# A change to a kernel

A Trainium2 kernel in raw Bass. Each change is traced through the code before it is run; then its result is given, and at the end why.

## The inputs

From the reference program:

~~~python
D_MODEL = 2048
BATCH = 1
SEQ = 256
DEPTH = 1
HEAD_DIM = 64
Q_CHUNK = 128
A_CONFIGS = ((128, 1), (512, 4), (2048, 16))
N_A_GROUPS = len(A_CONFIGS)
A_HEADS_PER_GROUP = 4
A_HEADS = N_A_GROUPS * A_HEADS_PER_GROUP
A_BLOCK = 128
B_HEADS = 8
MOBA_BLOCK = 256
MOBA_TOPK = 3
C_KV_HEADS = 3
C_GROUP = 4
C_HEADS = C_KV_HEADS * C_GROUP
CMP_STRIDE = 16
CMP_LEN = 2 * CMP_STRIDE
CMP_HIDDEN = 128
SLC_BLOCK = 64
SLC_TOPN = 16
WIN = 512
FORCE_SCORE = 1e9
N_HEADS = A_HEADS + B_HEADS + C_HEADS
MIX_WIDTH = N_HEADS * HEAD_DIM
A_WIDTH = 3 * A_HEADS * HEAD_DIM
B_WIDTH = 3 * B_HEADS * HEAD_DIM
C_Q_WIDTH = C_HEADS * HEAD_DIM
C_KV_WIDTH = 6 * C_KV_HEADS * HEAD_DIM
C_GATE_WIDTH = 3 * C_HEADS
IN_WIDTH = A_WIDTH + B_WIDTH + C_Q_WIDTH + C_KV_WIDTH + C_GATE_WIDTH
D_FF = 5632
CONV_WIDTH = 3
N_BUCKETS = 32
T5_MAX_DIST = 2048
EPS = 1e-6
NEG = -1e30
Q_SCALE = HEAD_DIM ** -0.5
PLE_DIM = 256
RMS_EPS = 1e-6
N_HEADS_2 = 16
QK_NOPE_DIM = 128
QK_ROPE_DIM = 64
Q_BLOCK = 128
def setup_inputs(seed=0):
    out = dict(first_inputs(seed))
    for name, value in second_inputs(seed + 1).items():
        if name != "x":
            out[name + "_2"] = value
    return out
def setup_inputs(seed=0):
    import zlib
    import numpy as np
    out = dict(_drawn_inputs(seed))
    spreads = {}
    factors = {'b_gate_2': 8.0,
     'q_norm_2': 4.885,
     'kv_norm_2': 3.661,
     'b_rg_a_2': 64.0,
     'b_rg_x_2': 63.598,
     'ple_norm_2': 25.015,
     'conv_b_2': 5.594,
     'ffn_norm_2': 2.708}
    for name, (base, spread) in spreads.items():
        noise = np.random.default_rng([zlib.crc32(name.encode()), seed]).standard_normal(out[name].shape)
        drawn = base * np.exp(spread * noise) if base else spread * noise
        out[name] = __import__('jax').numpy.asarray(drawn.astype(out[name].dtype))
    for name, factor in factors.items():
        out[name] = (out[name] * factor).astype(out[name].dtype)
    return out
~~~

## The kernel

This version passes the check below. Parts that the changes do not touch are left out, as marked.

~~~python
import concourse.bass as bass
from concourse import mybir
from contextlib import ExitStack
S = 256
# ... lines 5 to 17 stand in the diff
        out[name] = (at, at + n)
        at += n
    return out, at
VOFF, NVEC = offsets(VEC)
COFF, NCST = offsets(CST)
class Engine:
    def __init__(self, sem):
        self.sem, self.q, self.n, self.seen = sem, [], 0, {}
    def __call__(self, fn, waits=(), sig=True):
        self.q.append((self.fresh(waits), fn, (self.sem, 1) if sig else None))
        self.n += 1 if sig else 0
        return (self.sem, self.n) if sig else None
    def dma(self, fn, chan, waits=()):
        chan.n += 16
        self.q.append((self.fresh(waits), fn, (chan.sem, 16)))
        return (chan.sem, chan.n)
    def wait(self, waits):
        self.q.append((self.fresh(waits), None, None))
    def fresh(self, waits):
        out = []
        for t in waits:
            if t is not None and self.seen.get(id(t[0]), 0) < t[1]:
                self.seen[id(t[0])] = t[1]
                out.append(t)
        return out
    def last(self):
        return (self.sem, self.n) if self.n else None
    def play(self, eng):
        for waits, fn, inc in self.q:
            for sem, val in waits:
                eng.wait_ge(sem, val)
            if fn is not None:
                ins = fn(eng)
                if inc is not None:
                    ins.then_inc(*inc)
class Chan:
    def __init__(self, sem):
        self.sem, self.n = sem, 0
class Buf:
    def __init__(self, ap, chan=None):
        self.ap, self.chan, self.free, self.busy = ap, chan, [], False
class Ring:
    def __init__(self, bufs):
        self.bufs, self.i = bufs, 0
    def next(self):
        b = self.bufs[self.i % len(self.bufs)]
        self.i += 1
        return b
def program(nc, D, out):
    fp32, f32r = mybir.dt.float32, mybir.dt.float32r
    u32, i32 = mybir.dt.uint32, mybir.dt.int32
# ... lines 69 to 74 left out
    XT = tiled(keep("XT", 16 * S))
    HH, HL = tiled(keep("HH", 16 * S, f32r)), tiled(keep("HL", 16 * S, f32r))
    raw_sb = keep("raw", NRAW * COLS)
    sph, spl = keep("sph", NSPL * COLS, f32r), keep("spl", NSPL * COLS, f32r)
    vec, cst, ones, nrm = keep("vec", NVEC), keep("cst", NCST), keep("ones", 128), keep("nrm", 3 * S)
    banks = [base.enter_context(nc.psum_tensor(f"ps{i}", [128, 512], fp32)) for i in range(8)]
    sems = {}
    def sem(name):
        if name not in sems:
            sems[name] = base.enter_context(nc.semaphore(name))
        return sems[name]
    def walk(plan, run):
        P, A, V, G, SP = (Engine(sem(f"s_{n}")) for n in ("pe", "act", "dve", "pool", "sp"))
        raw = Ring([Buf(raw_sb[:, i * COLS:(i + 1) * COLS], Chan(sem(f"s_w{i}"))) for i in range(NRAW)])
        spr = Ring([Buf((sph[:, i * COLS:(i + 1) * COLS], spl[:, i * COLS:(i + 1) * COLS]))
                    for i in range(NSPL)])
        bank = [Buf(b[:, :]) for b in banks]
        PP, PS, PT, PO = Ring(bank[0:2]), Ring(bank[2:4]), Ring(bank[4:6]), Ring(bank[6:8])
        names = [0]
        def share(pp, sc, pt):
            for ring, a, b in ((PP, 0, pp), (PS, pp, pp + sc), (PT, pp + sc, pp + sc + pt), (PO, pp + sc + pt, 8)):
                ring.bufs, ring.i = bank[a:b], 0
# ... lines 97 to 99 left out
        def cc(name):
            a, b = COFF[name]
            return cst[:, a:b]
        def allocator(stack):
            def alloc(cols, dt=fp32):
                names[0] += 1
                t = stack.enter_context(nc.sbuf_tensor(f"t{run}_{names[0]}", [128, cols], dt))
                return t[:, :]
            return alloc
        def tiles(ap):
            return ap.rearrange("p (k t) -> p k t", t=S)
# ... lines 111 to 115 left out
        def mm(o, l, r, start, stop, waits=(), sig=False):
            return P(lambda e: e.matmul(o, lhsT=l, rhs=r, start=start, stop=stop), waits, sig)
        def tr(o, i, waits=(), sig=False):
            idn = cc("ident")
            return P(lambda e: e.transpose(o, i, idn), waits, sig)
        def act(o, i, f, waits=(), **kw):
            return A(lambda e: e.activation(o, i, f, **kw), waits)
        def tt(o, a, b, op, waits=()):
            return V(lambda e: e.tensor_tensor(o, a, b, op), waits)
        def ts(o, a, s1, s2, op0, op1=None, waits=()):
            if op1 is None:
                return V(lambda e: e.tensor_scalar(o, a, s1, None, op0), waits)
            return V(lambda e: e.tensor_scalar(o, a, s1, s2, op0, op1), waits)
        def stt(o, a, s, b, op0, op1, waits=()):
            return V(lambda e: e.scalar_tensor_tensor(out=o, in0=a, scalar=s, in1=b, op0=op0, op1=op1), waits)
        def red(o, i, op, waits=(), **kw):
            return V(lambda e: e.tensor_reduce(o, i, AX, op, **kw), waits)
        def recip(o, i, waits=()):
            return V(lambda e: e.reciprocal(o, i), waits)
        def vcopy(o, i, waits=()):
            return V(lambda e: e.tensor_copy(o, i), waits)
        def vset(o, v, waits=()):
            return V(lambda e: e.memset(o, v), waits)
        flip = [0]
        def copy(o, i, waits):
            flip[0] ^= 1
            if flip[0]:
                return act(o, i, ACT.Copy, waits)
            return vcopy(o, i, waits)
        def halves(hi, lo, src, waits):
            t = act(hi, src, ACT.Copy, waits)
# ... lines 147 to 149 left out
        def pump():
# ... lines 151 to 153 left out
            while moved:
                moved = False
                if at["dma"] < len(plan):
                    r = raw.bufs[at["dma"] % NRAW]
                    if not r.busy:
                        src, view, after, cut = plan[at["dma"]]
                        dst = view(r.ap)
                        tok = SP.dma(lambda e, d=dst, s=src: e.dma_start(d, s), r.chan, r.free + after)
                        r.busy = True
                        ready.append((r, tok))
                        at["dma"] += 1
                        moved = True
                if at["split"] < at["dma"]:
# ... lines 167 to 171 left out
                    elif not spr.bufs[spr.i % NSPL].busy:
                        b = spr.next()
# ... lines 174 to 180 left out
        def piece(src, cut=True, view=None, after=()):
            n = src.free_size()
            parts = src.shape[0]
            listed.append((src, view or (lambda ap: ap[0:parts, 0:n]), list(after), cut))
            if plan is None:
                return (spr.bufs[0] if cut else raw.bufs[0]), None
            if at["split"] <= at["use"]:
                pump()
            got = ready[at["use"]]
            at["use"] += 1
            return got
# ... lines 192 to 195 left out
        def go(gen):
            for _ in gen:
                pass
        def linT(srcs, rhs, rhs_toks, n, evac, ks=None):
            ps = PP.next()
            o = ps.ap[:, 0:S]
            kt = sum(s.free_size() // 128 for s in srcs)
            ks = ks or range(kt)
            k = 0
            for src in srcs:
                b, ld = piece(src)
                for j in range(src.free_size() // 128):
                    last = j == src.free_size() // 128 - 1
                    for a, c in THREE:
                        end = last and (a, c) == THREE[-1]
                        tok = mm(o, b.ap[a][:, j * 128:(j + 1) * 128], rhs[c][:, ks[k], :], k == 0 and a + c == 0,
                                 k == kt - 1 and (a, c) == THREE[-1],
                                 [ld, rhs_toks[ks[k]]] + (ps.free if k == 0 else []), end)
                    k += 1
                done(b, tok)
                if k == kt:
                    ps.free = evac(n, o, tok)
                yield
        def linN(srcs, lhs, lhs_toks, cols, evac):
            pss = [PP.next(), PP.next()]
            kt = sum(s.free_size() // cols for s in srcs)
            k0 = 0
            for src in srcs:
                b, ld = piece(src)
                nk = src.free_size() // cols
                for i in range(2):
                    ps = pss[i]
                    for j in range(nk):
                        k = k0 + j
                        for a, c in THREE:
                            tok = mm(ps.ap[:, 0:cols], lhs[c][:, k, i * 128:(i + 1) * 128],
                                     b.ap[a][:, j * cols:(j + 1) * cols], k == 0 and a + c == 0,
                                     k == kt - 1 and (a, c) == THREE[-1],
                                     [ld, lhs_toks[k]] + (ps.free if k == 0 else []),
                                     j == nk - 1 and (a, c) == THREE[-1])
                    if k0 + nk == kt:
                        ps.free = evac(i, ps.ap[:, 0:cols], tok)
                k0 += nk
                done(b, tok)
                yield
# ... lines 241 to 247 stand in the diff
                t = act(b.ap, src[:, k, :], ACT.Square, [toks[k]] + b.free)
                t = mm(ps.ap[:, 0:S], ones[:, :], b.ap, k == 0, k == nkt - 1,
                       [t, t_ones] + (ps.free if k == 0 else []), True)
                b.free = [t]
            var, dev, inv = (nrm[:, i * S:(i + 1) * S] for i in range(3))
            t = ts(var, ps.ap[:, 0:S], 1.0 / (nkt * 128), 1e-6, ALU.mult, ALU.add, [t])
            ps.free = [t]
            t = act(dev, var, ACT.Sqrt, [t])
# ... lines 256 to 270 stand in the diff
        def residual(n, o, tok):
            xt[n] = tt(XT[:, n, :], o, XT[:, n, :], ALU.add, [tok, xt[n]])
            return [xt[n]]
        def smalls(tile, n):
            return Ring([Buf(tile[:, 8 * i:8 * i + 8]) for i in range(n)])
        def softmax(job, SB, small):
            nk = (job["i"] + 1) * 128
            c = small.next()
            parts, scale = job["parts"], job.get("scale", 1.0)
            for n, u in enumerate(parts):
                ps = PS.next()
                for j, (l, r) in enumerate(u["qk"]):
                    tok = mm(ps.ap[:, 0:nk], l, r, j == 0, j == len(u["qk"]) - 1,
                             u["toks"] + (ps.free if j == 0 else []), j == len(u["qk"]) - 1)
                b = u["buf"] = SB.next()
                o, i0, i1, ac = b.ap[:, 0:nk], ps.ap[:, 0:nk], u["bias"], c.ap[:, n:n + 1]
                t = V(lambda e, o=o, i0=i0, i1=i1, ac=ac: e.tensor_tensor_reduce(
                    out=o, in0=i0, in1=i1, scale=1.0, scalar=LOW, op0=ALU.add, op1=ALU.max, accum_out=ac),
                    [tok] + u["btoks"] + b.free + c.free)
                ps.free = [t]
            if len(parts) == 1:
                t = ts(c.ap[:, 3:4], c.ap[:, 0:1], -scale, None, ALU.mult, waits=[t])
            else:
                t = red(c.ap[:, 3:4], c.ap[:, 0:len(parts)], ALU.max, [t], negate=True)
            for n, u in enumerate(parts):
                o = u["buf"].ap[:, 0:nk]
                t2 = act(o, o, ACT.Exp, [t], bias=c.ap[:, 3:4], scale=scale, accum_out=c.ap[:, 4 + n:5 + n])
            if len(parts) > 1:
                t2 = red(c.ap[:, 7:8], c.ap[:, 4:4 + len(parts)], ALU.add, [t2])
# ... lines 300 to 302 left out
            for u in parts:
                o = u["buf"].ap[:, 0:nk]
                if job.get("gate") is not None:
                    u["p"] = ts(o, o, c.ap[:, 7:8], job["gate"], ALU.mult, ALU.mult, [t2] + job["gtoks"])
                else:
                    u["p"] = ts(o, o, c.ap[:, 7:8], None, ALU.mult, waits=[t2])
            c.free = [u["p"]]
        def transposed(job, PB):
            i = job["i"]
            for u in job["parts"]:
                pt = PT.next()
                for b in range(i + 1):
                    tok = tr(pt.ap[:, b * 128:(b + 1) * 128], u["buf"].ap[:, b * 128:(b + 1) * 128],
                             [u["p"]] + pt.free, b == i)
                u["buf"].free = [tok]
                pb = u["pb"] = PB.next()
                u["pT"] = copy(pb.ap[:, 0:(i + 1) * 128], pt.ap[:, 0:(i + 1) * 128], [tok] + pb.free)
                pt.free = [u["pT"]]
# ... lines 321 to 330 left out
        def weave(jobs, front, back, PB, fillers, lag=2):
            todo = [list(f) + [0, None][len(f) - 2:] for f in fillers]
            steps = len(jobs) + lag + 1
            now = [None]
            def advance(n, most, due):
                while most > 0 and (todo or now[0]):
                    if now[0] is None:
                        free = [f for f in todo if f[2] <= n]
                        if not free:
                            return
                        soon = [f for f in free if f[3] is not None]
                        now[0] = soon[0] if soon and (due or soon[0][3] <= n + 8) else free[0]
                        todo.remove(now[0])
                    if next(now[0][0], True):
# ... lines 345 to 348 left out
            for n in range(steps):
# ... lines 350 to 353 left out
                if n < len(jobs):
                    while any(f[3] is not None and f[3] <= n for f in todo + [now[0]] * (now[0] is not None)):
                        advance(n, 1, True)
                    front(jobs[n])
                left = sum(f[1] for f in todo) + (now[0][1] if now[0] else 0)
# ... lines 359 to 361 left out
        ch_c, ch_v, ch_x, ch_b, ch_t = (Chan(sem(f"s_{n}")) for n in ("c", "v", "x", "b", "t"))
# ... lines 363 to 366 left out
        xt = [t_x] * 16
        H = (HH, HL)
        st = ExitStack()
        al = allocator(st)
# ... lines 371 to 377 left out
        SB = Ring([Buf(al(S)) for _ in range(7)])
        PB = Ring([Buf(al(S)) for _ in range(3)])
        NT = Ring(PB.bufs + SB.bufs[0:2])
# ... lines 381 to 407 left out
        def make_bias(head, slot, after=()):
            src = bass.AP(D["toe"].tensor, head * 384, [[1, 128], [384, 4], [1, 256]])
            s, ld = piece(src, False, lambda ap: ap.rearrange("p (h t) -> p h t", h=4), [td])
# ... lines 411 to 422 left out
        def to_q(n, slot, after=()):
            def f(_, o, tok):
                tq[slot] = act(qT[:, slot, :], o, ACT.Copy, [tok] + list(after), scale=0.125)
                return [tq[slot]]
            return linT(two(D["w_in"], n), H, ht, 0, f)
        def to_k(w, n, slot, after=()):
            def f(_, o, tok):
                tk[slot] = vcopy(kT[:, slot, :], o, [tok] + list(after))
                return [tk[slot]]
            return linT(two(w, n), H, ht, 0, f)
        def to_v(w, n, at, after=()):
            def f(i, o, tok):
                tv[at, i] = copy(vN[:, i, at:at + 128], o, [tok] + list(after))
                return [tv[at, i]]
# ... lines 437 to 450 left out
        def compress(br):
            ps = PP.next()
            for p in range(4):
                s, ld = piece(D["cw1"][br, p], False)
# ... lines 455 to 507 left out
        def compressed(i):
            pc = Pc[:, i, :, 0:15]
            ng = cc("cmpneg")[:, 15 * i:15 * i + 15].unsqueeze(1).to_broadcast([128, 6, 15])
            ok = cc("cmp01")[:, 15 * i:15 * i + 15].unsqueeze(1).to_broadcast([128, 12, 15])
# ... lines 512 to 527 left out
            t = ts(dn, dn, 1e-30, None, ALU.max, waits=[t])
# ... lines 529 to 531 left out
        def compressed_T(i, t):
            pt = PT.next()
# ... lines 534 to 571 left out
                for n, tile in enumerate(job["tiles"]):
                    ot[tile] = copy(oT[:, tile, :], job["ps"][n].ap[:, 0:S], [tok])
                    job["ps"][n].free = [ot[tile]]
# ... lines 575 to 590 left out
        todo = []
# ... lines 592 to 609 left out
        todo = [(make_bias(12 + 4 * q, 4 * q, room), 1) for q in range(2)]
# ... lines 611 to 630 left out
        todo = [(linT([D["w_out"][n, :, 0:768], D["w_out"][n, :, 1280:2048]], H, os_, n, residual, early), 2)
# ... lines 632 to 638 left out
        al = allocator(st)
# ... lines 640 to 642 left out
        NT = Ring([Buf(al(S)) for _ in range(5)])
# ... lines 644 to 650 left out
        def up(n, ffb, k, ft):
            got = []
# ... lines 653 to 668 left out
        before = None
# ... lines 670 to 677 left out
        xt = rmsnorm(XT, "norm_final", 16, xt, NT, dst=XT)
# ... lines 679 to 681 left out
        al = allocator(st)
# ... lines 683 to 686 left out
        al = allocator(st2)
# ... lines 688 to 692 left out
        SB = Ring([Buf(al(S)) for _ in range(4)])
        PB = Ring([Buf(al(S)) for _ in range(3)])
        small = smalls(al(64), 8)
        RW = Ring([Buf(al(S), Chan(sem(f"s_r{i}"))) for i in range(2)])
# ... lines 697 to 700 left out
        NT = Ring([Buf(Y[:, i, :]) for i in range(10, 16)])
# ... lines 702 to 705 left out
            def f(n, o, tok):
                lt[base + n] = copy(lat[:, base + n, :], o, [tok])
                return [lt[base + n]]
# ... lines 709 to 713 left out
        def rope(o, dst, waits):
            sw = RO.next()
            for b in (0, 64):
                for x, y in ((b, b + 32), (b + 32, b)):
                    t = act(sw.ap[x:x + 32, :], o[y:y + 32, :], ACT.Copy, waits + sw.free)
# ... lines 719 to 732 left out
        t1 = ts(sp[1], sp[0], 2.0, None, ALU.add, waits=[t])
# ... lines 734 to 737 left out
        for d in (15, 13, 11, 9, 7, 5, 3, 1):
            t2 = tt(sp[3], sp[3], sp[2], ALU.mult, [t2])
            t2 = ts(sp[3], sp[3], 1.0 / d, None, ALU.add, waits=[t2])
        t2 = tt(sp[3], sp[3], sp[1], ALU.mult, [t2])
        t2 = ts(sp[3], sp[3], 16.0, None, ALU.mult, waits=[t2])
        t2 = ts(sp[0], lam, -1.0, 0.0, ALU.mult, ALU.max, [t2])
        t2 = stt(sp[3], sp[0], 8.0, sp[3], ALU.mult, ALU.add, [t2])
        t_sp = ts(sp[2], sp[3], -1.0, None, ALU.mult, waits=[t2])
        yt = [None] * 16
        def recurrent(j):
# ... lines 748 to 751 left out
            got = []
# ... lines 753 to 776 left out
            t = ts(z, w, 1.0, None, ALU.add, waits=[t_t])
# ... lines 778 to 792 left out
        to = [None] * 16
        heads = {}
        def project(p):
# ... lines 796 to 799 left out
                def f(_, o, tok):
                    d["t"].append(copy(dst, o, [tok] + hb.free))
                    return [d["t"][-1]]
# ... lines 803 to 806 left out
            def f_v(i, o, tok):
                d["t"].append(copy(mv[:, i, :], o, [tok] + hb.free))
                return [d["t"][-1]]
            for j in range(2):
                yield from linT([D["w_qn"][2 * p + j]], Lq, lq, 0, put(qn[:, j, :]))
            yield from linT([D["w_qp"][p]], Lq, lq, 0, f_qp)
            for j in range(2):
                yield from linT([D["w_kn"][2 * p + j]], Lk, lk, 0, put(kn[:, j, :]))
            yield from linN([D["w_v"][p]], Lk, lk, 256, f_v)
            heads[p] = d
        def mla_front(job):
# ... lines 818 to 821 left out
            job["parts"] = [{
                "qk": [(qn[:, j, i * 128:(i + 1) * 128], kn[:, j, 0:nk]),
                       (qp[b:b + 64, i * 128:(i + 1) * 128], kp[b:b + 64, 0:nk])],
                "toks": d["t"] + [kpt[0]], "bias": cc("mask")[:, 128 - 128 * i:S], "btoks": [t_cst],
# ... lines 826 to 841 left out
        for h in range(16):
            ps = PO.next()
            for i in range(2):
                jobs.append({"h": h, "i": i, "ps": ps, "scale": 192.0 ** -0.5})
        go(project(0))
        go(recurrent(3))
        go(project(1))
        todo = []
        for p in range(6):
            todo += [(recurrent(4 + 2 * p), 4), (project(2 + p), 7, 4 * p + 3, 4 * p + 8), (recurrent(5 + 2 * p), 4)]
        weave(jobs, mla_front, mla_back, PB, todo)
# ... lines 853 to 855 left out
        al = allocator(st2)
        OQ = tiles(al(16 * S, f32r)), tiles(al(16 * S, f32r))
        YQ = tiles(al(16 * S, f32r)), tiles(al(16 * S, f32r))
        GB = Ring([Buf(nrm[:, i * S:(i + 1) * S]) for i in range(3)])
        tos, tys, tm = [None] * 16, [None] * 16, [None] * 16
        M = o2
        def f_sig(g, col):
            def f(_, o, tok):
                g.free = [act(g.ap, o, ACT.Sigmoid, [tok, t_vec] + g.free, bias=vcol("b_gate_2", col))]
                return g.free
# ... lines 866 to 868 left out
        for n in range(16):
            g = GB.next()
            def f_o(m, o, tok):
                tm[m] = tt(M[:, m, :], o, g.ap, ALU.mult, [tok, tos[m]] + g.free)
                g.free = [tm[m]]
                return [tm[m]]
            go(linT(two(D["w_ga"], n), H, n4, n, f_sig(g, n)))
            go(linT(two(D["w_attn_o"], n), OQ, tos, n, f_o))
            tys[n] = halves(YQ[0][:, n, :], YQ[1][:, n, :], Y[:, n, :], [yt[n]])
        oq_read = [P.last()]
        tms = [None] * 16
        for n in range(16):
            g = GB.next()
            def f_y2(m, o, tok):
                t = tt(g.ap, o, g.ap, ALU.mult, [tok] + g.free)
                t1 = tt(M[:, m, :], M[:, m, :], g.ap, ALU.add, [t, tm[m]])
                g.free = [t1]
                tms[m] = halves(OQ[0][:, m, :], OQ[1][:, m, :], M[:, m, :], [t1] + oq_read)
                return [t]
            go(linT(two(D["w_gr"], n), H, n4, n, f_sig(g, 16 + n)))
            go(linT(two(D["w_rnn_o"], n), YQ, tys, n, f_y2))
        for n in range(16):
            go(linT(two(D["w_out_2"], n), OQ, tms, n, residual))
        ends = fence()
        st2.close()
# ... lines 894 to 909 stand in the diff
        til = al(32).bitcast(u32).rearrange("p (c k) -> p c k", c=2)
# ... lines 911 to 940 stand in the diff
            t = V(lambda e: e.max(vals[:, 0:8], src), [tok])
            V(lambda e: e.max_index(idx[:, 0:8], vals[:, 0:8], src), [t])
            t = V(lambda e: e.match_replace(w, vals[:, 0:8], src, LOW), [t] + b.free)
            t = V(lambda e: e.max(vals[:, 8:16], w), [t])
# ... lines 945 to 954 stand in the diff
                         sk[:, n * 128:(n + 1) * 128], True, True, [tpq[n], t_sk] + ps.free, c == 1)
            b = SC.next()
# ... lines 957 to 971 stand in the diff
            for c in range(2):
                a = tt(oh[c], bf[:, 16 * c:16 * c + 16].unsqueeze(2).to_broadcast([128, 16, 16]),
# ... lines 974 to 1020 stand in the diff
            for c in range(16):
                pt = PT.next()
                tok = tr(pt.ap[:, 0:128], acc[:, c * 128:(c + 1) * 128], [last["acc"]] + pt.free, True)
                x = XT[:, c, i * 128:(i + 1) * 128]
# ... lines 1025 to 1044 stand in the diff
        al = allocator(st)
        GB = Ring([Buf(al(S)) for _ in range(3)])
        NT = Ring([Buf(al(S)) for _ in range(6)])
        ppT = tiles(al(2 * S))
        pph = tiles(al(2 * S, f32r)), tiles(al(2 * S, f32r))
        fin = tiles(al(16 * S))
        ch_p, ch_o = Chan(sem("s_p")), Chan(sem("s_out"))
        t_pp = SP.dma(lambda e: e.dma_start(ppT, D["pT"].rearrange("(k p) t -> p k t", p=128)), ch_p,
                      [e.last() for e in (P, A, V)])
        n6 = rmsnorm(XT, "ple_norm_2", 16, xt, NT, pair=H)
        tph = [halves(pph[0][:, k, :], pph[1][:, k, :], ppT[:, k, :], [t_pp]) for k in range(2)]
        for n in range(16):
            g = GB.next()
            def f_pg(m, o, tok):
                g.free = [act(g.ap, o, ACT.Sigmoid, [tok] + g.free)]
                return g.free
            def f_pp(m, o, tok):
                t = tt(g.ap, o, g.ap, ALU.mult, [tok] + g.free)
                xt[m] = tt(XT[:, m, :], XT[:, m, :], g.ap, ALU.add, [t, xt[m]])
                g.free = [xt[m]]
                return [t]
            go(linT(two(D["w_ple_gate"], n), H, n6, n, f_pg))
            go(linT([D["w_ple_proj"][n]], pph, tph, n, f_pp))
        t_f = rmsnorm(XT, "final_norm_2", 16, xt, NT, dst=fin)
        for c in range(4):
            t = SP.dma(lambda e, c=c: e.dma_start(
                out[512 * c:512 * c + 512, :].rearrange("(k p) t -> p k t", p=128), fin[:, 4 * c:4 * c + 4, :]),
                ch_o, [t_f[4 * c + 3]])
        SP.wait([t])
        st.close()
        return listed, (P, A, V, G, SP)
    with base:
        listed, _ = walk(None, 0)
        _, (P, A, V, G, SP) = walk(listed, 1)
        block = base.enter_context(nc.Block())
        @block.sync
        def _(eng):
            SP.play(eng)
        @block.tensor
        def _(eng):
            P.play(eng)
        @block.scalar
        def _(eng):
            A.play(eng)
        @block.vector
        def _(eng):
            V.play(eng)
        @block.gpsimd
        def _(eng):
            G.play(eng)
def constants():
    import numpy as np
    import math
    f = np.float32
    p = np.arange(128)
    ident = np.eye(128, dtype=f)
    mask = np.where(np.arange(256)[None, :] <= 128 + p[:, None], 0.0, NEG).astype(f)
    half = 32
    inv = (1.0 / (np.float32(10000.0) ** (np.arange(half, dtype=f) / f(half)))).astype(f)
    ang = np.arange(256, dtype=f)[:, None] * inv[None, :]
    cos, sin = np.cos(ang).astype(f).T, np.sin(ang).astype(f).T
    cos4 = np.concatenate([cos] * 4, 0)
    sin4 = np.concatenate([-sin, sin, -sin, sin], 0)
# ... lines 1108 to 1114 stand in the diff
    large = 16 + (np.log(nf / f(16)) / f(math.log(2048 / 16)) * f(16)).astype(np.int32)
    bucket = np.where(n < 16, n, np.minimum(large, 31))
    oneh = np.zeros((33, 4, 384), f)
    for v, (d, far) in enumerate(((1, 128), (4, 512), (16, 2048), (1, 10 ** 6))):
        good = (dist >= 0) & (dist % d == 0) & (dist <= far)
        oneh[bucket, v, np.arange(384)] = good
        oneh[32, v] = np.where(good, 0.0, NEG)
    return np.ascontiguousarray(cst.astype(f)), np.ascontiguousarray(oneh.reshape(33, 4 * 384))
def layout(inp):
    import numpy as np
    g = {k: np.asarray(v) for k, v in inp.items()}
    def tiles(w, c=128):
        k, n = w.shape
        return np.ascontiguousarray(w.reshape(k // 128, 128, n // c, c).transpose(2, 1, 0, 3)).reshape(
            n // c, 128, (k // 128) * c)
    def cols(v):
        v = v.reshape(-1, v.shape[-1])
        return v.reshape(v.shape[0], -1, 128).transpose(2, 0, 1).reshape(128, -1)
    d = {}
    x = g["x"][0]
    d["xT"] = np.ascontiguousarray(x.T)
    d["pT"] = np.ascontiguousarray(g["p_2"][0, 0].T)
    d["vec"] = np.ascontiguousarray(np.concatenate([cols(g[n]) for n, _ in VEC], 1))
    d["cst"], d["oneh"] = constants()
    d["relT"] = np.ascontiguousarray(np.concatenate(
        [g["rel_table"].T, np.ones((1, 32), np.float32)], 0))
    d["peT"] = np.ascontiguousarray(g["cmp_pe"][0].transpose(2, 0, 1)).reshape(64, 64)
    d["cw2"] = np.ascontiguousarray(g["cmp_w2"][0].transpose(1, 0, 2)).reshape(128, 128)
    d["cw1"] = np.ascontiguousarray(
        g["cmp_w1"][0].reshape(2, 4, 8, 64, 128).transpose(0, 1, 3, 2, 4)).reshape(2, 4, 64, 1024)
    w = g["w_in"][0]
    d["w_in"] = tiles(w[:, :4608])
    kv = w[:, 4608:5760].reshape(2048, 6, 3, 64)
    d["w_cmp"] = tiles(kv[:, 0:2].reshape(2048, 384))
    d["w_kdup"] = tiles(np.stack([kv[:, 2:5:2]] * 2, 3).reshape(2048, 768))
    d["w_vc"] = tiles(kv[:, 3:6:2].reshape(2048, 384))
    d["w_gate"] = tiles(w[:, 5760:], 36)[0]
    d["w_out"] = tiles(g["w_out"][0])
    d["w_up"] = tiles(g["w_up"][0])
    d["w_down"] = tiles(g["w_down"][0])
    w = g["w_in_2"][0]
    at = 0
    for name, n in (("w_cq", 768), ("w_ckv", 512), ("w_kr", 64), ("w_xr", 2048),
                       ("w_yr", 2048), ("w_ga", 2048), ("w_gr", 2048)):
        part = w[:, at:at + n]
        d[name] = tiles(np.concatenate([part, part], 1) if n == 64 else part, 128)
        at += n
    w = g["w_uq_2"][0].reshape(768, 16, 192)
    d["w_qn"] = tiles(np.ascontiguousarray(w[:, :, :128]).reshape(768, 2048))
    d["w_qp"] = tiles(np.ascontiguousarray(w[:, :, 128:]).reshape(768, 1024))
    w = g["w_ukv_2"][0].reshape(512, 16, 256)
    d["w_kn"] = tiles(np.ascontiguousarray(w[:, :, :128]).reshape(512, 2048))
    d["w_v"] = tiles(np.ascontiguousarray(w[:, :, 128:]).reshape(512, 2048), 256)
    d["w_rg"] = np.ascontiguousarray(np.concatenate([g["w_rg_a_2"][0], g["w_rg_x_2"][0]], 2))
    for name in ("w_attn_o", "w_rnn_o", "w_out", "w_peer_q", "w_ple_gate", "w_ple_proj"):
# ... lines 1170 to 1176 stand in the diff
    import numpy as np
    import concourse.bacc as bacc
    from concourse.bass_utils import run_bass_kernel_spmd as run
    nc = bacc.Bacc("TRN2", target_bir_lowering=False, num_devices=1)
# ... lines 1181 to 1186 stand in the diff
    r = run(nc, [arrays], core_ids=[0])
    return np.ascontiguousarray(r.results[0]["out_0"].T)[None]
~~~

## The check

Each version is built for the chip and then run in the instruction-level simulator with its race detector on. The run must end, and the outputs must be finite and agree with the reference within bounds. A version can fail by a data race, a semaphore race, a deadlock, NaN or inf, wrong values, a read of memory that it has not written, or a refusal by the build. The simulator fills memory that was never written with NaN and refuses most reads of bytes that still belong to an earlier tile.

## Change 1, to the kernel above

~~~diff
--- before.py
+++ after.py
@@ -5,13 +5,14 @@
 NRAW = 5
 NSPL = 4
 COLS = 1024
+UD = 1536
 NEG = -1e30
 LOW = -3.0e38
 VEC = [("norm_attn", 16), ("norm_mlp", 16), ("norm_final", 16), ("attn_norm_2", 16), ("q_norm_2", 6),
        ("kv_norm_2", 4), ("ffn_norm_2", 16), ("ple_norm_2", 16), ("final_norm_2", 16), ("conv_w", 264),
        ("conv_b", 88), ("conv_w_2", 64), ("conv_b_2", 16), ("b_rg_a_2", 16), ("b_rg_x_2", 16),
        ("lru_lambda_2", 16), ("b_gate_2", 32)]
-CST = [("ident", 128), ("exch", 128), ("mask", 256), ("cos", 256), ("sin", 256), ("cmp01", 30), ("cmpneg", 30), ("iota", 16)]
+CST = [("ident", 128), ("exch", 128), ("mask", 256), ("cos", 256), ("sin", 256), ("cmp01", 30), ("cmpneg", 30), ("iota", 16), ("row", 2)]
 def offsets(table):
     at, out = 0, {}
     for name, n in table:
@@ -241,7 +242,7 @@
         def two(w, n):
             h = w.shape[2] // 2
             return [w[n, :, 0:h], w[n, :, h:2 * h]]
-        def rmsnorm(src, gain, nkt, toks, NT, pair=None, dst=None, after=()):
+        def rmsnorm(src, gain, nkt, toks, NT, pair=None, dst=None, after=(), first=0):
             ps = PP.next()
             for k in range(nkt):
                 b = NT.next()
@@ -256,15 +257,16 @@
             t = recip(inv, dev, [t])
             out_t = []
             for k in range(nkt):
-                if dst is not None:
-                    o, free = dst[:, k, :], []
+                kept = dst is not None and k >= first
+                if kept:
+                    o, free = dst[:, k - first, :], []
                 else:
                     b = NT.next()
                     o, free = b.ap, b.free
                 t1 = stt(o, src[:, k, :], vcol(gain, k), inv, ALU.mult, ALU.mult, [t, toks[k], t_vec] + free)
                 if pair is not None:
                     t1 = halves(pair[0][:, k, :], pair[1][:, k, :], o, [t1] + list(after))
-                if dst is None:
+                if not kept:
                     b.free = [t1]
                 out_t.append(t1)
             return out_t
@@ -894,16 +896,18 @@
         st.close()
         st = ExitStack()
         al = allocator(st)
-        share(4, 0, 4)
+        share(4, 1, 3)
         sk = al(2048)
-        xn = al(2 * 2048).rearrange("p (i c) -> p i c", i=2)
+        UT = 2048 - UD
+        xn = al(2 * UT).rearrange("p (i c) -> p i c", i=2)
         acc = al(2048)
-        pq = tiles(al(16 * S))
-        eidx = al(256).bitcast(i32).rearrange("p (i k) -> p i k", i=2)
-        gat = al(256).rearrange("p (i k) -> p i k", i=2)
-        actv = al(256).rearrange("p (i k) -> p i k", i=2)
+        pqs = al(16 * S)
+        pq = tiles(pqs)
+        eidx, epos = (al(256).bitcast(i32).rearrange("p (i k) -> p i k", i=2) for _ in range(2))
+        gat, actv, elem = (al(256).rearrange("p (i k) -> p i k", i=2) for _ in range(3))
         SC = Ring([Buf(al(256)) for _ in range(2)])
         s2 = Ring([Buf(al(256)) for _ in range(2)])
+        ST = Ring([Buf(al(512), Chan(sem(f"s_a{i}"))) for i in range(2)])
         cand = al(256).rearrange("p (a b) -> p a b", a=16)
         oh = [al(256).rearrange("p (a b) -> p a b", a=16) for _ in range(2)]
         tvl, tfl = (al(32).rearrange("p (c k) -> p c k", c=2) for _ in range(2))
@@ -911,30 +915,37 @@
         bv, bf, e1 = al(16), al(32), al(32)
         bc, bd = al(16).bitcast(u32), al(32).bitcast(u32)
         hsm = al(8)
-        n5s = al(16 * S)
-        n5 = tiles(n5s)
-        more = [al(2048) for _ in range(2)]
+        n5 = tiles(al(UT // 128 * S))
+        big = [al(2048) for _ in range(3)]
         NT = Ring([Buf(pq[:, i, :]) for i in range(5)])
-        t_n5 = rmsnorm(XT, "ffn_norm_2", 16, xt, NT, pair=H, dst=n5)
+        t_n5 = rmsnorm(XT, "ffn_norm_2", 16, xt, NT, pair=H, dst=n5, first=UD // 128)
         ch_k = Chan(sem("s_k"))
         t_sk = SP.dma(lambda e: e.dma_start(sk, D["subkeys"]), ch_k, ends)
         tpq = [None] * 16
-        pq_free = [P.last()]
+        pq_free = [P.last(), V.last()]
         def f_pq(n, o, tok):
             tpq[n] = act(pq[:, n, :], o, ACT.Copy, [tok] + pq_free)
             return [tpq[n]]
         def to_pq(n):
-            go(linT(two(D["w_peer_q"], n), H, t_n5, n, f_pq))
+            return linT(two(D["w_peer_q"], n), H, t_n5, n, f_pq)
+        stored = {}
+        def dense(c):
+            def f(i, o, tok):
+                b = ST.next()
+                t = act(b.ap, o, ACT.Copy, [tok] + b.free)
+                dst = D["dense"][i * 128:(i + 1) * 128, 512 * c:512 * c + 512]
+                b.free = [SP.dma(lambda e: e.dma_start(dst, b.ap), b.chan, [t])]
+                stored[b] = b.free[0]
+                return [t]
+            return linN([D["u_dense"][c, :, j:j + COLS] for j in range(0, 4 * UD, COLS)], H, t_n5, 512, f)
         txn = [None, None]
         def natural(i):
-            for c in range(4):
-                pt = PT.next()
-                for k in range(4):
-                    tok = tr(pt.ap[:, k * 128:(k + 1) * 128], n5[:, 4 * c + k, i * 128:(i + 1) * 128],
-                             [t_n5[4 * c + k]] + pt.free, k == 3)
-                txn[i] = act(xn[:, i, 512 * c:512 * c + 512], pt.ap, ACT.Copy, [tok])
-                pt.free = [txn[i]]
-            return tok
+            pt = PT.next()
+            for k in range(UT // 128):
+                tok = tr(pt.ap[:, k * 128:(k + 1) * 128], n5[:, k, i * 128:(i + 1) * 128],
+                         [t_n5[UD // 128 + k]] + pt.free, k == UT // 128 - 1)
+            txn[i] = act(xn[:, i, :], pt.ap[:, 0:UT], ACT.Copy, [tok])
+            pt.free = [txn[i]]
         def top16(vals, idx, src, n, tok):
             b = s2.next()
             w = b.ap[:, 0:n]
@@ -945,10 +956,9 @@
             t = V(lambda e: e.max_index(idx[:, 8:16], vals[:, 8:16], w), [t])
             b.free = [t]
             return t
-        tga, tei = {}, {}
-        scored = {}
+        tga, tei, tep, scored, tpart, tco = {}, {}, {}, {}, {}, {}
         def score(i, h):
-            ps = PP.next()
+            ps = PS.next()
             for c in range(2):
                 n = 2 * h + c
                 tok = mm(ps.ap[:, c * 128:(c + 1) * 128], pq[:, n, i * 128:(i + 1) * 128],
@@ -957,15 +967,18 @@
             t = act(b.ap, ps.ap[:, 0:256], ACT.Copy, [tok] + b.free)
             ps.free = [t]
             scored[i, h] = (b, t)
+            return tok
         def select(i, h):
             b, t = scored[i, h]
             for c in range(2):
                 t2 = top16(tvl[:, c, :], til[:, c, :], b.ap[:, c * 128:(c + 1) * 128], 128, t)
+                yield
             b.free = [t2]
             t = vcopy(tfl, til, [t2])
             t = tt(cand, tvl[:, 0, :].unsqueeze(2).to_broadcast([128, 16, 16]),
                    tvl[:, 1, :].unsqueeze(1).to_broadcast([128, 16, 16]), ALU.add, [t2])
             t2 = top16(bv, bc, cand.rearrange("p a b -> p (a b)"), 256, t)
+            yield
             for c, (op, k) in enumerate(((ALU.logical_shift_right, 4), (ALU.bitwise_and, 15))):
                 t = ts(bd[:, 16 * c:16 * c + 16], bc, k, None, op, waits=[t2])
             t = vcopy(bf, bd, [t])
@@ -974,47 +987,92 @@
                        cc("iota").unsqueeze(1).to_broadcast([128, 16, 16]), ALU.is_equal, [t, t_cst])
                 a = tt(oh[c], oh[c], tfl[:, c, :].unsqueeze(1).to_broadcast([128, 16, 16]), ALU.mult, [a])
                 a = red(e1[:, 16 * c:16 * c + 16], oh[c], ALU.add, [a])
+                yield
             a = stt(e1[:, 0:16], e1[:, 0:16], 128.0, e1[:, 16:32], ALU.mult, ALU.add, [a])
             tei[i, h] = vcopy(eidx[:, i, 16 * h:16 * h + 16], e1[:, 0:16], [a])
+            a = ts(e1[:, 16:32], e1[:, 0:16], cc("row")[:, i:i + 1], None, ALU.add, waits=[a])
+            tep[i, h] = vcopy(epos[:, i, 16 * h:16 * h + 16], e1[:, 16:32], [a])
             g = gat[:, i, 16 * h:16 * h + 16]
             t = ts(g, bv, bv[:, 0:1], None, ALU.subtract, waits=[t2])
             t = act(g, g, ACT.Exp, [t], accum_out=hsm[:, 0:1])
             t = recip(hsm[:, 0:1], hsm[:, 0:1], [t])
             tga[i, h] = ts(g, g, hsm[:, 0:1], None, ALU.mult, waits=[t])
-        t_nat = [natural(0), natural(1)]
-        rows = Ring([Buf(m, Chan(sem(f"s_g{j}"))) for j, m in enumerate(more)]
-                    + [Buf(n5s[:, 2048 * j:2048 * j + 2048], Chan(sem(f"s_g{2 + j}"))) for j in range(2)])
-        for b in rows.bufs[2:4]:
-            b.free = t_nat + [t_n5[-1]]
-        def gather(table, i, k):
-            s = rows.next()
-            ix = eidx[:, i, k:k + 1]
-            tok = G.dma(lambda e: e.indirect_dma_start(
-                out=s.ap, out_offset=None, in_=D[table],
-                in_offset=bass.IndirectOffsetOnAxis(ap=ix, axis=0)), s.chan, [tei[i, k // 16]] + s.free)
-            return s, tok
-        tco = {}
-        last = {"acc": None, "read": []}
+            for k in range(16 * h, 16 * h + 16):
+                s = rows_u.next()
+                got[i, k] = s, gather("u_rest", s.ap, s.chan, eidx[:, i, k:k + 1], [tei[i, h]] + s.free)
+            yield
+        per = 2048 // UT
+        rows_u = Ring([Buf(b[:, j * UT:(j + 1) * UT], Chan(sem(f"s_u{n}_{j}")))
+                       for n, b in enumerate(big + [acc]) for j in range(per)])
+        ch_e = [Chan(sem(f"s_e{j}")) for j in range(2)]
+        got = {}
+        def gather(table, dst, chan, ix, waits):
+            return G.dma(lambda e: e.indirect_dma_start(
+                out=dst, out_offset=None, in_=D[table],
+                in_offset=bass.IndirectOffsetOnAxis(ap=ix, axis=0)), chan, waits)
         def experts_in(i, h):
             for k in range(16 * h, 16 * h + 16):
-                s, ld = gather("peer_u", i, k)
+                s, ld = got[i, k]
                 a, x, ac = s.ap, xn[:, i, :], actv[:, i, k:k + 1]
-                t = V(lambda e, a=a, x=x, ac=ac: e.tensor_tensor_reduce(
+                tpart[i, h] = V(lambda e, a=a, x=x, ac=ac: e.tensor_tensor_reduce(
                     out=a, in0=a, in1=x, scale=1.0, scalar=0.0, op0=ALU.mult, op1=ALU.add, accum_out=ac),
                     [ld, txn[i]])
-                s.free = [t]
+                s.free = [tpart[i, h]]
+                yield
+        def together(main, *side):
+            side = list(side)
+            for gen, n in main:
+                for _ in gen:
+                    for j in range(3):
+                        while side and next(side[0], True):
+                            side.pop(0)
+            for gen in side:
+                go(gen)
+        go(to_pq(0))
+        go(to_pq(1))
+        for i in range(2):
+            natural(i)
+        todo = [(i, h) for i in range(2) for h in range(8)]
+        tok = None
+        for n in range(17):
+            main, side = [], []
+            if n:
+                side.append(experts_in(*todo[n - 1]))
+            if n < 16:
+                tok = score(*todo[n])
+                side.append(select(*todo[n]))
+                main += [(to_pq(2 * n + j), 2) for j in (2, 3) if n < 7]
+                main += [(dense(2 * n + j), UD // 256) for j in range(2)]
+            together(main, *side)
+        written = list(stored.values())
+        rows_v = Ring([Buf(b, Chan(sem(f"s_v{j}"))) for j, b in enumerate(
+            big + [pqs[:, 0:2048], pqs[:, 2048:4096]])])
+        for b in rows_v.bufs[0:3]:
+            b.free = [tpart[1, 7]]
+        for b in rows_v.bufs[3:5]:
+            b.free = [tok]
+        last = {"acc": None, "read": [tpart[1, 7]]}
+        def pick(n):
+            i, h = todo[n]
+            for k in range(16 * h, 16 * h + 16):
+                t = gather("dense_flat", elem[:, i, k:k + 1], ch_e[n % 2], epos[:, i, k:k + 1], [tep[i, h]] + written)
+            got[i, h] = t
+        def coefficients(n):
+            i, h = todo[n]
             a = actv[:, i, 16 * h:16 * h + 16]
-            tco[i, h] = act(a, a, ACT.Gelu_apprx_tanh, [t])
-        def experts_out(i, h):
-            a = actv[:, i, 16 * h:16 * h + 16]
-            t = tt(a, a, gat[:, i, 16 * h:16 * h + 16], ALU.mult, [tco[i, h], tga[i, h]])
+            t = tt(a, a, elem[:, i, 16 * h:16 * h + 16], ALU.add, [got[i, h], tpart[i, h]])
+            t = act(a, a, ACT.Gelu_apprx_tanh, [t])
+            tco[i, h] = tt(a, a, gat[:, i, 16 * h:16 * h + 16], ALU.mult, [t, tga[i, h]])
+        def experts_out(n):
+            i, h = todo[n]
             for k in range(16 * h, 16 * h + 16):
-                s, ld = gather("peer_v", i, k)
+                s = rows_v.next()
+                ld = gather("peer_v", s.ap, s.chan, eidx[:, i, k:k + 1], [tei[i, h]] + s.free)
                 c = actv[:, i, k:k + 1]
                 if k == 0:
-                    t = ts(acc, s.ap, c, None, ALU.mult, waits=[t, ld] + last["read"])
+                    t = ts(acc, s.ap, c, None, ALU.mult, waits=[tco[i, h], ld] + last["read"])
                 else:
-                    t = stt(acc, s.ap, c, acc, ALU.mult, ALU.add, [t, ld, last["acc"]])
+                    t = stt(acc, s.ap, c, acc, ALU.mult, ALU.add, [tco[i, h], ld, last["acc"]])
                 s.free = [t]
                 last["acc"] = t
         def merge(i):
@@ -1025,20 +1083,14 @@
                 xt[c] = tt(x, pt.ap[:, 0:128], x, ALU.add, [tok, xt[c]])
                 pt.free = [xt[c]]
             last["read"] = [tok]
-        for n in range(18):
-            if n < 8:
-                to_pq(2 * n)
-                to_pq(2 * n + 1)
-            if n < 16:
-                score(n // 8, n % 8)
-                select(n // 8, n % 8)
-            if 1 <= n < 17:
-                experts_in((n - 1) // 8, (n - 1) % 8)
-            if n >= 2:
-                experts_out((n - 2) // 8, (n - 2) % 8)
-            if n == 9:
-                merge(0)
-        merge(1)
+        pick(0)
+        for n in range(16):
+            if n + 1 < 16:
+                pick(n + 1)
+            coefficients(n)
+            experts_out(n)
+            if n % 8 == 7:
+                merge(n // 8)
         fence()
         st.close()
         st = ExitStack()
@@ -1108,7 +1160,8 @@
     end = np.arange(15) * 16 + 31
     ok = np.stack([(end[None, :] <= (128 * i + p)[:, None]) for i in range(2)], 1).reshape(128, 30)
     iota = np.broadcast_to(np.arange(16, dtype=f), (128, 16))
-    cst = np.concatenate([ident, ident[:, ::-1], mask, cos4, sin4, ok.astype(f), np.where(ok, 0.0, NEG).astype(f), iota], 1)
+    cst = np.concatenate([ident, ident[:, ::-1], mask, cos4, sin4, ok.astype(f), np.where(ok, 0.0, NEG).astype(f), iota,
+                          np.stack([p * 16384, (p + 128) * 16384], 1).astype(f)], 1)
     dist = 255 - np.arange(384)
     n = np.maximum(dist, 0)
     nf = np.maximum(n, 1).astype(f)
@@ -1170,7 +1223,10 @@
         d[name + ("_2" if name == "w_out" else "")] = tiles(g[name + "_2"][0])
     d["subkeys"] = np.ascontiguousarray(
         g["peer_subkeys_2"][0].reshape(16, 128, 128).transpose(2, 0, 1)).reshape(128, 2048)
-    d["peer_u"] = g["peer_u_2"][0]
+    u = g["peer_u_2"][0]
+    d["u_dense"] = np.ascontiguousarray(
+        u[:, :UD].reshape(32, 512, UD // 128, 128).transpose(0, 3, 2, 1)).reshape(32, 128, 4 * UD)
+    d["u_rest"] = np.ascontiguousarray(u[:, UD:])
     d["peer_v"] = g["peer_v_2"][0]
     return d
 def kernel(**inputs):
@@ -1181,6 +1237,8 @@
     arrays = {f"in_{k}": np.ascontiguousarray(v) for k, v in layout(inputs).items()}
     D = {k[3:]: nc.dram_tensor(k, v.shape, mybir.dt.from_np(v.dtype), kind="ExternalInput").ap()
          for k, v in arrays.items()}
+    D["dense"] = nc.dram_tensor("dense_scratch", (256, 16384), mybir.dt.float32).ap()
+    D["dense_flat"] = D["dense"].rearrange("t (e o) -> (t e) o", o=1)
     D["toe"] = nc.dram_tensor("toe_scratch", (32, 384), mybir.dt.float32).ap()
     out = nc.dram_tensor("out_0", (2048, S), mybir.dt.float32, kind="ExternalOutput").ap()
     program(nc, D, out)
~~~

### Trace

1. Hunks in order.
   - `UD = 1536` and a two-column constant `row`.
   - `rmsnorm` gains `first`.
   - The expert phase gets `share(4, 1, 3)`, narrower `xn` and `n5`, new `epos`, `elem` and `ST`, and three `big` buffers.
   - `to_pq` now returns a generator. `dense(c)` multiplies H by `u_dense` and stores to DRAM through `ST`.
   - `natural` uses one bank for each i. `score` moves to PS. `select` yields, fills `epos`, and issues gathers from `u_rest` into `rows_u`.
   - `together` interleaves. `pick`, `coefficients` and `experts_out` form a second pass over `rows_v`.
   - The host adds `row`, `u_dense`, `u_rest` and the scratch `dense` with its flat view.

2. Constants. `row` is p*16384 and (p+128)*16384, shape (128, 2), appended last in both `CST` and the concatenation. The largest sum is 255*16384 + 16383 = 4194303. The Trainium skill's VectorE page says integers are exact only below 2^24, so the fp32 `ts` and the copy to int32 are exact. `cc("row")[:, i:i+1]` is a [P, 1] fp32 scalar, and V has already waited on `t_cst` in the `is_equal` step of the same `select`.

3. `rmsnorm` with `first=12`. For k = 0..11, `kept` is false, so `o` is an NT buffer. `free` is the P token from the first loop or the previous `halves` token, and `b.free = [t1]` follows. For k = 12..15, `o` is `dst[:, k - first, :]`, tiles 0..3 of an `n5` holding 512/128*256 = 1024 columns. Other callers have first = 0, so nothing moves for them.
   Can `f_pq` overwrite an NT tile of pq that `halves` still reads? `pq_free` now adds `V.last()`. The tail of `halves` is left out; its first read is on A, and `V.last()` covers that read and any V read if the tail is on V and waits for A's copy. The gap closes.

4. PSUM. `share(4, 1, 3)` gives PP banks 0-3, PS bank 4, PT banks 5-7, and PO none. Nothing printed later in this phase takes PO. `score` sets `ps.free` to the A copy's token, so the single PS bank is serialised. In `natural`, four 128-column transposes fill 512 columns, exactly one bank. `dense` takes two PP banks; `cols` = 512 fp32 is 2 KiB, one bank, and within the 512-column moving limit. Each bank belongs to one open group at a time because the main generators run one after another.

5. `dense` shapes. j runs over 0, 1024, ..., 5120: six pieces with nk = 2, so kt = 12. Host element [c, p, k*512 + e] is u[512c + e, 128k + p]. The stationary operand is H tile k, tokens i*128 onward. The result is [128 tokens, 512 experts], stored in `dense[i*128.., 512*c..]`. c = 2n + j for n = 0..15 covers 0..31, hence all 16384 columns. The tail `u[:, 1536:]` meets `n5` tiles 12..15. The two partial dot products cover 2048 rows once.

6. The `ST` stores. Sixty-four stores alternate over two buffers, each with its own `Chan`. A's copy waits on `b.free`, the previous store's completion, so increments on one channel are ordered. The final values are 32*16 = 512. `stored[b]` keeps the last token of each buffer, and `written` is read after all sixteen trips. Do the G gathers see every store? `pick` waits on both full counts, which the DMA page of the Trainium skill requires for landed data. `b` and `dst` are locals of each call of `f`, so the lambda does not pick up later values.

7. `together` and slot reuse. At n = 0, side is `select(0,0)`; at n = 1 it is `experts_in(0,0)`, then `select(0,1)`. `next(side[0], True)` yields None while alive and True when exhausted, so `select` begins only after `experts_in` has ended.
   UT = 512 gives per = 4, and four areas give 16 slots, one head exactly. `select` for head n asks for `s.free` after `experts_in` for head n-1 has set it. Middle trip n = 8: slot 0's gather waits on the reduce for head 7, k = 112, which itself waited on that slot's previous DMA. At n = 16 main is empty and `experts_in(1,7)` runs through the final `go`. Each slot has its own semaphore with one DMA outstanding.

8. pq availability. Tiles 0 and 1 are produced before the loop; step n adds 2n+2 and 2n+3 for n < 7, the last being 14 and 15 at n = 6. `score` at step n+1 needs those, and i = 1 reuses all. Both walks execute the same piece order, since the side generators never call `piece`.

9. Second pass buffers. `rows_v` uses three `big` areas and the two halves of `pqs` (4096 columns). The first three are freed by `tpart[1,7]`, the last reduce on V. The halves are freed by `tok`, the signalled second matmul of `score(1,7)`, the last reader of pq. `acc` served as four gather slots; its first `ts` lists `last["read"] = [tpart[1,7]]`, which its wait on `tco[0,0]`, a later token of V, already covers. For i = 1, k = 0 it waits on the transposes of `merge(0)`.

10. Can the shared channel `ch_e[n % 2]` satisfy a wait early? `pick(0)` puts sixteen DMAs on channel 0 and the wait is for the whole 256, so no partial count suffices. The next use, `pick(2)`, is queued on G after `experts_out(0)`. That routine's sixth gather reuses a `rows_v` slot and waits on V's `ts` for k = 0, which follows V's wait for 256. So increments toward 512 start after that wait. The same holds for `pick(15)` after `experts_out(13)`.

11. `got` changes meaning: `got[i, k]` holds pairs in the first loop, and `pick` overwrites `got[i, h]` with tokens. All `experts_in` have finished by then, and `pick(n+1)` runs before `coefficients(n+1)`. `coefficients` adds `elem` to the partial sum, applies gelu, then multiplies by the gate: the old order with the sum completed first.

12. Deadlock: every wait names a token made earlier in the single generation order, and each engine plays that order, the SP stores among the loads included. No cycle can form.

13. Space: in this phase the changed areas go from 21248 to 18688 columns, so the phase shrinks. In the next phase ppT waits on P, A and V; the ST stores are behind G's wait and then V's.

14. Is the flat gather legal? `dense` is contiguous, so "t (e o) -> (t e) o" merges cleanly to 4194304 rows of one element. The output is [128, 1] fp32, with one int32 index per partition from `epos`, awaited through `tep`. Four-byte runs are slow but not barred. The Trainium skill does not say whether so long an index axis is limited; that is the residual doubt.

15. Weighing: no fault was found on any traced path. The riskiest new access is the DRAM read of `dense_flat` behind stores from another queue, closed by `[tep[i, h]] + written`. Next is the reuse of `acc` and `pqs`, closed by `tpart[1, 7]` and `tok`. The forecast is a pass, with a builder refusal of the one-element gather as the main alternative.

Verdict before the run: it passes the check (chance of passing: 83 in 100).

### Result

The version passed the check.

## Why change 1 passed

A near version failed with a data race:

~~~text
RaceCondition: Single-core race (core 0)
WRITE(t1_115) without proper synchronization with prior op WRITE(t1_115) that updates s_u0_0 to 16, but this WRITE only waited on s_u0_0 >= 0. Both are SDMA packets (numbered per (queue, engine) ring, over the whole run, in the order their producers registered them): prior is packets on SWDGE queue 0 (qPoolDynamic) engines 0,1,2,3,4,5,6,7,8,9,10,11,12,13,14,15 (#0 on engine 0); current is packets on SWDGE queue 0 (qPoolDynamic) engines 0,1,2,3,4,5,6,7,8,9,10,11,12,13,14,15 (#12 on engine 0): same ring (engine 0), but no packet from #0 up to (not including) #12 carries DMB or WB, and a bit on t [cut]
[cut]
~~~

From that version to this one:

~~~diff
--- before.py
+++ after.py
@@ -1004,5 +1004,5 @@
         per = 2048 // UT
         rows_u = Ring([Buf(b[:, j * UT:(j + 1) * UT], Chan(sem(f"s_u{n}_{j}")))
-                       for n, b in enumerate(big) for j in range(per)])
+                       for n, b in enumerate(big + [acc]) for j in range(per)])
         ch_e = [Chan(sem(f"s_e{j}")) for j in range(2)]
         got = {}
@@ -1052,5 +1052,5 @@
         for b in rows_v.bufs[3:5]:
             b.free = [tok]
-        last = {"acc": None, "read": []}
+        last = {"acc": None, "read": [tpart[1, 7]]}
         def pick(n):
             i, h = todo[n]
~~~

The riskiest line is the ring of gather slots in `rows_u`. `select` for one head issues sixteen `u_rest` gathers, and `s.free` is set only when `experts_in` for that head runs, in the next trip. So every slot must be used at most once per head.

UT = 512 gives `per` = 4. `big + [acc]` is four areas, hence 16 slots. Slot 0's next gather belongs to the next head, and `together` runs `experts_in` to its end before that `select` starts, so `s.free` holds the reduce's token.

The near version has `enumerate(big)`: 3 × 4 = 12 slots. The gather at k = 12 takes slot 0 again while its `s.free` is still empty, so it overwrites the first gather's rows with nothing ordering the two. The message matches: two writes of `t1_115`, the second having "only waited on s_u0_0 >= 0", #0 against #12.

The rule is the DMA page's: the same engine or queue does not order two DMA writes of the same bytes, and is no substitute for a wait on the first one's full completion semaphore. The message applies it.

Because `acc` now holds slots, `last` starts with `[tpart[1, 7]]`; the first write of `acc` also waits on `tco[0, 0]`, a later token of V, which already covers the last reduce, so `fresh` drops the entry. No run shows `acc` in the ring without that entry: not run.

The trace in hindsight. The forecast was right. Step 7 decided it: "16 slots, one head exactly", with `select` starting after `experts_in` ends. Step 9 covers `acc`.

Step 5 is false in "meets `n5` tiles 12..15": `n5` has four tiles, indices 0 to 3, as step 3 says; they hold model tiles 12 to 15. Step 13's totals, called "the changed areas", also count `sk`, `acc` and `pq`, whose sizes do not change; the fall of 2560 columns stands.

Step 3 rests partly on the left-out tail of `halves`, and step 12 on the partly left-out `pump`. The pass settles, for the build and simulator, step 14's doubt about the one-element gather over 256 × 16384 = 4194304 rows, and the absence of deadlock. A chip run is not shown.

To carry over. When gathers are issued a whole batch before their readers are traced, count the ring's slots against the batch: a slot taken twice before its free token is set gives a DMA write with no wait.
